# A change to a kernel

A Trainium2 kernel in Tile. Each change is traced through the code before it is run; then its result is given, and at the end why.

## The inputs

From the reference program:

~~~python
D_MODEL = 1024
BATCH = 1
SEQ = 1024
DEPTH = 2
HEAD_DIM = 64
ROPE_THETA = 10000.0
Q_BLOCK = 128
NORM_EPS = 1e-6
NEG_INF = -1e30
BIG = 1e30
NSA_HEADS = 8
NSA_GROUPS = 2
NSA_HPG = NSA_HEADS // NSA_GROUPS
CMP_BLOCK = 32
CMP_STRIDE = 16
SEL_BLOCK = 64
SEL_TOPK = 16
WINDOW = 512
NSA_Q_CHUNK = 64
DIFF_HEADS = 4
DIFF_VDIM = 2 * HEAD_DIM
SB_HEADS = D_MODEL // HEAD_DIM
SB_WIDTH = SB_HEADS * HEAD_DIM
FFN_HIDDEN = -(-(8 * D_MODEL) // (3 * 256)) * 256
NSA_Q_W = NSA_HEADS * HEAD_DIM
NSA_KV_W = NSA_GROUPS * HEAD_DIM
NSA_GATE_W = 3 * NSA_HEADS
DIFF_QK_W = DIFF_HEADS * 2 * HEAD_DIM
DIFF_V_W = DIFF_HEADS * DIFF_VDIM
EVEN_SIZES = (NSA_Q_W, NSA_KV_W, NSA_KV_W, NSA_KV_W, NSA_KV_W, NSA_KV_W, NSA_KV_W,
              NSA_GATE_W, DIFF_QK_W, DIFF_QK_W, DIFF_V_W)
EVEN_IN = sum(EVEN_SIZES)
EVEN_OUT = NSA_HEADS * HEAD_DIM + DIFF_HEADS * DIFF_VDIM
N_EVEN = (DEPTH + 1) // 2
N_ODD = DEPTH // 2
kernel_name = "nsa_diff_stickbreaking_hybrid"
def setup_inputs(seed: int = 0) -> dict:
    key = jax.random.key(seed)
    ks = jax.random.split(key, 24)
    d = D_MODEL
    return {
        "x": _nrm(ks[0], (BATCH, SEQ, d), 1.0),
        "norm_mix": 1.0 + _nrm(ks[1], (DEPTH, d), 0.02),
        "norm_ffn": 1.0 + _nrm(ks[2], (DEPTH, d), 0.02),
        "norm_final": 1.0 + _nrm(ks[3], (d,), 0.02),
        "even_w_in": _nrm(ks[4], (N_EVEN, d, EVEN_IN), d ** -0.5),
        "even_w_out": _nrm(ks[5], (N_EVEN, EVEN_OUT, d), EVEN_OUT ** -0.5),
        "cmp_pos_k": _nrm(ks[6], (N_EVEN, CMP_BLOCK, HEAD_DIM), 0.3),
        "cmp_w_k": _nrm(ks[7], (N_EVEN, CMP_BLOCK * HEAD_DIM, HEAD_DIM), (CMP_BLOCK * HEAD_DIM) ** -0.5),
        "cmp_pos_v": _nrm(ks[8], (N_EVEN, CMP_BLOCK, HEAD_DIM), 0.3),
        "cmp_w_v": _nrm(ks[9], (N_EVEN, CMP_BLOCK * HEAD_DIM, HEAD_DIM), (CMP_BLOCK * HEAD_DIM) ** -0.5),
        "diff_lq1": _nrm(ks[10], (N_EVEN, HEAD_DIM), 0.1),
        "diff_lk1": _nrm(ks[11], (N_EVEN, HEAD_DIM), 0.1),
        "diff_lq2": _nrm(ks[12], (N_EVEN, HEAD_DIM), 0.1),
        "diff_lk2": _nrm(ks[13], (N_EVEN, HEAD_DIM), 0.1),
        "diff_subln": 1.0 + _nrm(ks[14], (N_EVEN, DIFF_VDIM), 0.02),
        "odd_w_in": _nrm(ks[15], (N_ODD, d, 3 * SB_WIDTH), d ** -0.5),
        "odd_w_out": _nrm(ks[16], (N_ODD, SB_WIDTH, d), SB_WIDTH ** -0.5),
        "ffn_w_gate": _nrm(ks[17], (DEPTH, d, FFN_HIDDEN), d ** -0.5),
        "ffn_w_up": _nrm(ks[18], (DEPTH, d, FFN_HIDDEN), d ** -0.5),
        "ffn_w_down": _nrm(ks[19], (DEPTH, FFN_HIDDEN, d), FFN_HIDDEN ** -0.5),
    }
def setup_inputs(seed=0):
    import zlib
    import numpy as np
    out = dict(_drawn_inputs(seed))
    spreads = {}
    factors = {'norm_ffn': 3.044,
     'norm_final': 3.002,
     'cmp_pos_k': 8.0,
     'diff_lq1': 8.0,
     'diff_subln': 4.751}
    for name, (base, spread) in spreads.items():
        noise = np.random.default_rng([zlib.crc32(name.encode()), seed]).standard_normal(out[name].shape)
        drawn = base * np.exp(spread * noise) if base else spread * noise
        out[name] = __import__('jax').numpy.asarray(drawn.astype(out[name].dtype))
    for name, factor in factors.items():
        out[name] = (out[name] * factor).astype(out[name].dtype)
    return out
~~~

## The kernel

This version passes the check below.

~~~python
import math
from contextlib import ExitStack
import numpy as np
import concourse.bass as bass
import concourse.tile as tile
from concourse import mybir
from concourse.masks import make_identity
from concourse._compat import with_exitstack
F32 = mybir.dt.float32
F32R = mybir.dt.float32r
BF16 = mybir.dt.bfloat16
AF = mybir.ActivationFunctionType
ALU = mybir.AluOpType
AX = mybir.AxisListType
PSUM = bass.MemoryType.PSUM
DRAM = bass.MemoryType.DRAM
S = 1024
D = 1024
NT = S // 128
KT = D // 128
FH = 2816
HT = FH // 128
EPS = 1e-6
NEG = -1e30
LAM_INIT = 0.8 - 0.6 * math.exp(-0.3 * 0)
SCALE = 64 ** -0.5
NQ0, KC0, VC0, KS0, VS0, KW0, VW0, GL0, DQ0, DK0, DV0 = (
    0, 512, 640, 768, 896, 1024, 1152, 1280, 1304, 1816, 2328)
@with_exitstack
def trunk(ctx: ExitStack, tc: tile.TileContext, x, norm_mix, norm_ffn, norm_final,
          even_w_in, even_w_out, cmp_pos_k, cmp_w_k, cmp_pos_v, cmp_w_v,
          diff_lq1, diff_lk1, diff_lq2, diff_lk2, diff_subln,
          odd_w_in, odd_w_out, ffn_w_gate, ffn_w_up, ffn_w_down, rope_tab, out):
    nc = tc.nc
    x_d = x[0]
    out_d = out[0]
    cp = ctx.enter_context(tc.tile_pool(name="cp", bufs=1))
    hp = ctx.enter_context(tc.tile_pool(name="hp", bufs=1))
    wp = ctx.enter_context(tc.tile_pool(name="wp", bufs=3))
    ps = ctx.enter_context(tc.tile_pool(name="ps", bufs=2, space=PSUM))
    dp = ctx.enter_context(tc.tile_pool(name="dp", bufs=1, space=DRAM))
    def pool(name, bufs):
        return tc.tile_pool(name=name, bufs=bufs, reuse_waits="tile")
    def ps_s(name):
        return ps.tile([128, 2, 512], F32, name=name, tag="s", bufs=2)
    def ps_t(name):
        return ps.tile([128, 512], F32, name=name, tag="t", bufs=2)
    def ps_o(name):
        return ps.tile([128, 512], F32, name=name, tag="o", bufs=1)
    def ps_pj(name):
        return ps.tile([128, 512], F32, name=name, tag="pj", bufs=1)
    ident = cp.tile([128, 128], F32, name="ident")
    make_identity(nc, ident)
    ident_r = cp.tile([128, 128], F32R, name="ident_r")
    nc.vector.tensor_copy(ident_r, ident)
    ident_b = cp.tile([128, 128], BF16, name="ident_b")
    nc.vector.tensor_copy(ident_b, ident)
    zero = cp.tile([128, 128], F32, name="zero")
    nc.vector.memset(zero, 0.0)
    def mask_tile(name, pattern, base, cmul, op, shape):
        m = cp.tile(shape, BF16, name=name)
        nc.gpsimd.memset(m, 0.0)
        nc.gpsimd.affine_select(m, m, pattern=pattern, compare_op=op, fill=NEG,
                                base=base, channel_multiplier=cmul)
        return m
    m_causal = mask_tile("m_causal", [[-1, 128]], 0, 1, ALU.is_ge, [128, 128])
    m_strict = mask_tile("m_strict", [[-1, 128]], -1, 1, ALU.is_ge, [128, 128])
    m_far = mask_tile("m_far", [[1, 128]], -1, -1, ALU.is_ge, [128, 128])
    def load_w(src, row0, nkt, segs, name, lo_eng=None, wpool=None):
        n = sum(w for _, w in segs)
        kpu = min(nkt, 1024 // n)
        units = []
        for k0 in range(0, nkt, kpu):
            kn = min(kpu, nkt - k0)
            raw = wp.tile([128, 1024], F32, name=f"{name}r{k0}", tag="raw", bufs=2)
            rv = raw[:, :kn * n].rearrange("p (k n) -> p k n", n=n)
            c = 0
            for off, w in segs:
                nc.sync.dma_start(
                    rv[:, :, c:c + w],
                    src[row0 + k0 * 128:row0 + (k0 + kn) * 128, off:off + w]
                    .rearrange("(k p) n -> p k n", p=128))
                c += w
            hi = (wpool or wp).tile([128, 1024], F32R, name=f"{name}h{k0}", tag="whi")
            lo = (wpool or wp).tile([128, 1024], F32R, name=f"{name}l{k0}", tag="wlo")
            nc.gpsimd.tensor_scalar(hi[:, :kn * n], raw[:, :kn * n], 1.0, 1.0,
                                    op0=ALU.mult, op1=ALU.mult)
            (lo_eng or nc.vector).tensor_tensor(lo[:, :kn * n], raw[:, :kn * n],
                                    hi[:, :kn * n].bitcast(F32), op=ALU.subtract)
            units.append((hi, lo))
        def at(kt):
            hi, lo = units[kt // kpu]
            j = (kt % kpu) * n
            return hi[:, j:j + n], lo[:, j:j + n]
        return at
    def mm3(o, a, b, start, stop):
        nc.tensor.matmul(o, a[0], b[0], start=start, stop=False)
        nc.tensor.matmul(o, a[0], b[1], start=False, stop=False)
        nc.tensor.matmul(o, a[1], b[0], start=False, stop=stop)
    def new_h(name):
        return [(hp.tile([128, KT, 512], F32R, name=f"{name}h{f}", tag=f"hTh{f}"),
                 hp.tile([128, KT, 512], F32R, name=f"{name}l{f}", tag=f"hTl{f}"))
                for f in range(2)]
    def h_tok(h, kt, tt):
        hi, lo = h[tt // 4]
        c = (tt % 4) * 128
        return hi[:, kt, c:c + 128], lo[:, kt, c:c + 128]
    def h_half(h, kt, f):
        return h[f][0][:, kt, :], h[f][1][:, kt, :]
    def alt(pf, i):
        return pf[i % len(pf)] if pf else None
    def proj_tok(h, tt, w, n, name, p=None):
        o = ps_pj(name) if p is None else p(name)
        for kt in range(KT):
            mm3(o[:, :n], h_tok(h, kt, tt), w(kt), kt == 0, kt == KT - 1)
        return o
    mhalf = cp.tile([128, 1], F32, name="mhalf")
    nc.vector.memset(mhalf, -0.5)
    def rstd_of(sp, ss, n, name):
        v = sp.tile([128, 1], F32, name=f"{name}v", tag="rsv", bufs=4)
        nc.vector.tensor_scalar(v, ss, 1.0 / n, EPS, op0=ALU.mult, op1=ALU.add)
        r = sp.tile([128, 1], F32, name=f"{name}r", tag="rsr", bufs=4)
        nc.gpsimd.tensor_tensor(r, v, mhalf, op=ALU.pow)
        return r
    def load_gain(sp, row, name):
        g = sp.tile([128, D], F32, name=name, tag="gain", bufs=1)
        nc.sync.dma_start(g, row.partition_broadcast(128))
        return g
    def norm_tile(sp, xt, gain, name):
        y = sp.tile([128, D], F32, name=f"{name}y", tag="ny", bufs=2)
        ss = sp.tile([128, 1], F32, name=f"{name}ss", tag="nss", bufs=4)
        nc.scalar.activation(y, xt, AF.Square, accum_out=ss)
        r = rstd_of(sp, ss, D, name)
        nc.vector.scalar_tensor_tensor(y, xt, r, gain, op0=ALU.mult, op1=ALU.mult)
        return y
    def put_h(h, y, tt, name):
        for b in range(2):
            t = ps_t(f"{name}t{b}")
            tv = t.rearrange("p (k c) -> p k c", c=128)
            for k in range(4):
                nc.tensor.transpose(tv[:, k, :], y[:, (b * 4 + k) * 128:(b * 4 + k + 1) * 128], ident)
            hi, lo = h[tt // 4]
            c = (tt % 4) * 128
            hs = hi[:, b * 4:b * 4 + 4, c:c + 128]
            nc.scalar.copy(hs, tv)
            nc.vector.tensor_tensor(lo[:, b * 4:b * 4 + 4, c:c + 128], tv, hs.bitcast(F32),
                                    op=ALU.subtract)
    def qk(s, qs, kst, k0, nk, masks):
        if nk <= 512:
            banks = [(0, 0, nk)]
        else:
            banks = [(0, 0, nk // 2), (1, nk // 2, nk // 2)]
        for b, off, n in banks:
            here = [(mo - off, m) for mo, m in masks if off <= mo < off + n]
            nn = max(n, 192)
            for i in range(2):
                nc.tensor.matmul(s[:, b, :nn], qs[i], kst[:, k0 + off:k0 + off + nn],
                                 start=i == 0, stop=(i == 1 and not here))
            for i, (mo, m) in enumerate(here):
                nc.tensor.matmul(s[:, b, mo:mo + 128], ident_b, m, start=False,
                                 stop=i == len(here) - 1)
        if nk <= 512:
            return s[:, 0, :nk]
        return s[:, :, :nk // 2]
    def like(p, sv, c0, nk):
        v = p[:, c0:c0 + nk]
        return v if len(sv.shape) == 2 else v.rearrange("p (b n) -> p b n", b=2)
    def softmax(sm, sv, pv, name, clamp=False):
        nmx = sm.tile([128, 1], F32, name=f"{name}m", tag="nmx", bufs=8)
        nc.vector.tensor_reduce(nmx, sv, axis=AX.X if len(sv.shape) == 2 else AX.XY,
                                op=ALU.max, negate=True)
        if clamp:
            nc.vector.tensor_scalar_min(nmx, nmx, 1e29)
        rs = sm.tile([128, 1], F32, name=f"{name}s", tag="rs", bufs=8)
        nc.scalar.activation(pv, sv, AF.Exp, bias=nmx, accum_out=rs)
        if clamp:
            nc.vector.tensor_scalar_max(rs, rs, 1e-30)
        r = sm.tile([128, 1], F32, name=f"{name}r", tag="rr", bufs=8)
        nc.vector.reciprocal(r, rs)
        return rs, r
    def run_segments(segs):
        pend = []
        lags = (0, 1, 3, 4)
        def push(u):
            pend.append(u)
            for st, lag in enumerate(lags):
                if len(pend) > lag and pend[-1 - lag] and pend[-1 - lag][st]:
                    pend[-1 - lag][st]()
        for units, fills in segs:
            work = [g for f in fills for g in [f]]
            n = sum(9 for _ in work)
            taken = 0
            def step():
                while work:
                    try:
                        next(work[0])
                        return True
                    except StopIteration:
                        work.pop(0)
                return False
            for i, u in enumerate(units):
                push(u)
                want = -(-n * (i + 1) // max(1, len(units)))
                while taken < want and step():
                    taken += 1
            while step():
                pass
        for _ in range(max(lags)):
            push(None)
    oT_d = dp.tile([KT, 128, S], F32, name="oT_d")
    def even_attention():
        ap = ctxA.enter_context(pool("ap", 2))
        sm = ctxA.enter_context(pool("smA", 4))
        sub = ap.tile([128, 128], F32, name="sub", bufs=1)
        nlam = ap.tile([128, 1], F32, name="nlam", bufs=1)
        h = new_h("ha")
        with pool("na", 2) as np_:
            gain = load_gain(np_, norm_mix[0], "gainA")
            for tt in range(NT):
                xt = np_.tile([128, D], F32, name=f"xa{tt}", tag="xa", bufs=3)
                nc.sync.dma_start(xt, x_d[tt * 128:(tt + 1) * 128, :])
                put_h(h, norm_tile(np_, xt, gain, f"na{tt}"), tt, f"pa{tt}")
        rope = ap.tile([128, NT, 160], F32, name="rope", bufs=1)
        nc.sync.dma_start(rope, rope_tab.rearrange("(t p) c -> p t c", p=128))
        gates = ap.tile([128, NT, 24], F32, name="gates", bufs=1)
        m_cmp = ap.tile([128, NT, 128], BF16, name="m_cmp", bufs=1)
        nc.gpsimd.memset(m_cmp, 0.0)
        nc.gpsimd.affine_select(m_cmp, m_cmp, pattern=[[128, NT], [-16, 128]],
                                compare_op=ALU.is_ge, fill=NEG, base=-31, channel_multiplier=1)
        w_in = even_w_in[0]
        def rope_on(src, n, tt, dst, name, scaled=False):
            nh = n // 64
            t1 = ap.tile([128, 256], F32, name=f"{name}t1", tag="rt1", bufs=1)
            t2 = ap.tile([128, 256], F32, name=f"{name}t2", tag="rt2", bufs=1)
            cc = rope[:, tt, None, 0:32].to_broadcast([128, 2 * nh, 32])
            ssn = rope[:, tt, None, 96:160] if scaled else rope[:, tt, None, 32:96]
            ssn = ssn.to_broadcast([128, nh, 64])
            t1v = t1[:, :n].rearrange("p (h d) -> p h d", d=32)
            sv = src.rearrange("p (h d) -> p h d", d=32)
            if scaled:
                nc.vector.scalar_tensor_tensor(t1v, sv, SCALE, cc, op0=ALU.mult, op1=ALU.mult)
            else:
                nc.vector.tensor_tensor(t1v, sv, cc, op=ALU.mult)
            nc.vector.tensor_tensor(
                t2[:, :n].rearrange("p (h t d) -> p h t d", t=2, d=32),
                src.rearrange("p (h t d) -> p h t d", t=2, d=32)[:, :, ::-1, :],
                ssn.rearrange("p h (t d) -> p h t d", t=2), op=ALU.mult)
            nc.gpsimd.tensor_tensor(dst, t1[:, :n], t2[:, :n], op=ALU.add)
        def q_chunk(c0, name, done, pf=None):
            w = load_w(w_in, 0, KT, [(c0, 256)], name, nc.gpsimd)
            q = ap.tile([128, NT, 256], F32, name=f"{name}qn", tag="qn", bufs=2)
            done(q)
            for tt in range(NT):
                o = proj_tok(h, tt, w, 256, f"{name}o{tt}", alt(pf, tt))
                rope_on(o[:, :256], 256, tt, q[:, tt, :], f"{name}_{tt}", True)
                yield
        def kv_chunk(segs, name, split_v, done, pf=None):
            w = load_w(w_in, 0, KT, segs, name, nc.gpsimd)
            ks = [ap.tile([128, S], F32R, name=f"{name}k{i}", tag="K", bufs=4) for i in range(2)]
            if split_v:
                vs = [ap.tile([128, NT, 128], F32R, name=f"{name}v{i}", tag="V", bufs=4) for i in range(2)]
            else:
                vs = ap.tile([128, NT, 128], F32, name=f"{name}v", tag="V", bufs=4)
            done((ks, vs))
            khls = []
            def k_stack(tt):
                t = ps_t(f"{name}kt{tt}").bitcast(F32R)
                for i in range(2):
                    nc.tensor.transpose(t[:, i * 128:(i + 1) * 128],
                                        khls[tt][:, i].rearrange("p a d -> p (a d)"), ident_r)
                for i in range(2):
                    nc.scalar.copy(ks[i][:, tt * 128:(tt + 1) * 128], t[:, i * 128:(i + 1) * 128].bitcast(F32))
            for tt in range(NT):
                o = proj_tok(h, tt, w, 256, f"{name}o{tt}", alt(pf, tt))
                kr = ap.tile([128, 128], F32, name=f"{name}kr{tt}", tag="kr")
                rope_on(o[:, :128], 128, tt, kr, f"{name}_{tt}")
                khl = ap.tile([128, 2, 2, 64], F32R, name=f"{name}khl{tt}", tag="khl", bufs=3)
                khls.append(khl)
                kv = kr.rearrange("p (g d) -> p g d", d=64)
                nc.scalar.copy(khl[:, :, 0, :], kv)
                nc.vector.tensor_tensor(khl[:, :, 1, :], kv, khl[:, :, 0, :].bitcast(F32), op=ALU.subtract)
                if split_v:
                    for i in range(2):
                        src = o[:, 128 + i * 64:192 + i * 64]
                        nc.scalar.copy(vs[i][:, tt, 0:64], src)
                        nc.vector.tensor_tensor(vs[i][:, tt, 64:128], src,
                                                vs[i][:, tt, 0:64].bitcast(F32), op=ALU.subtract)
                else:
                    nc.scalar.copy(vs[:, tt, :], o[:, 128:256])
                if tt > 1:
                    k_stack(tt - 2)
                yield
            k_stack(NT - 2)
            k_stack(NT - 1)
            yield
        kcst = ap.tile([128, 2, 192], F32R, name="kcst", bufs=1)
        vcst = ap.tile([128, 2, 128], F32R, name="vcst", bufs=1)
        for g in range(2):
            nc.vector.tensor_copy(kcst[:, g, 64:192], zero)
            nc.vector.tensor_copy(vcst[64:128, g, :], zero[64:128, :])
        def compress():
            with pool("cm", 1) as cm:
                wk = cm.tile([128, 16, 64], F32, name="wk")
                wv = cm.tile([128, 16, 64], F32, name="wv")
                nc.sync.dma_start(wk, cmp_w_k[0].rearrange("(j p) c -> p j c", p=128))
                nc.sync.dma_start(wv, cmp_w_v[0].rearrange("(j p) c -> p j c", p=128))
                pos = cm.tile([16, 2, 128], F32, name="pos")
                nc.sync.dma_start(pos[:, 0, :], cmp_pos_k[0].rearrange("(j o) d -> j (o d)", o=2))
                nc.sync.dma_start(pos[:, 1, :], cmp_pos_v[0].rearrange("(j o) d -> j (o d)", o=2))
                posT = cm.tile([128, 2, 16], F32, name="posT")
                t = ps_t("posp")
                for i in range(2):
                    nc.tensor.transpose(t[:, i * 16:(i + 1) * 16], pos[:, i, :], ident[:16, :16])
                nc.vector.tensor_copy(posT, t[:, :32].rearrange("p (i j) -> p i j", i=2))
                w = load_w(w_in, 0, KT, [(KC0, 256), (GL0, 24)], "cg")
                nat = ap.tile([128, NT, 256], F32, name="cnat", tag="qn", bufs=2)
                for tt in range(NT):
                    o = proj_tok(h, tt, w, 280, f"cgo{tt}", alt((ps_pj, ps_o), tt))
                    rope_on(o[:, :128], 128, tt, nat[:, tt, :128], f"cg_{tt}")
                    nc.scalar.copy(nat[:, tt, 128:], o[:, 128:256])
                    nc.scalar.activation(gates[:, tt, :], o[:, 256:280], AF.Sigmoid)
                lam4 = cm.tile([128, 4, 64], F32, name="lam4", bufs=1)
                for i, a in enumerate((diff_lq1, diff_lk1, diff_lq2, diff_lk2)):
                    nc.sync.dma_start(lam4[:, i, :], a[0].partition_broadcast(128))
                lamp = cm.tile([128, 2, 64], F32, name="lamp", bufs=1)
                nc.vector.tensor_tensor(lamp, lam4[:, 0::2, :], lam4[:, 1::2, :], op=ALU.mult)
                lam2 = cm.tile([128, 2], F32, name="lam2", bufs=1)
                nc.vector.tensor_reduce(lam2, lamp, axis=AX.X, op=ALU.add)
                nc.scalar.activation(lam2, lam2, AF.Exp)
                nc.vector.scalar_tensor_tensor(nlam, lam2[:, 1:2], -LAM_INIT, lam2[:, 0:1],
                                               op0=ALU.add, op1=ALU.subtract)
                nc.sync.dma_start(sub, diff_subln[0].partition_broadcast(128))
                nc.vector.tensor_scalar_mul(sub, sub, 1.0 - LAM_INIT)
                for i, wc in enumerate((wk, wv)):
                    a2 = cm.tile([128, 2, S], F32, name=f"a2{i}", tag="a2")
                    for f in range(2):
                        t = ps_t(f"a2t{i}{f}")
                        for k in range(4):
                            nc.tensor.transpose(t[:, k * 128:(k + 1) * 128],
                                                nat[:, f * 4 + k, i * 128:(i + 1) * 128], ident)
                        for g in range(2):
                            sl = slice(g * 64, (g + 1) * 64)
                            nc.scalar.copy(a2[0:64, g, f * 512:(f + 1) * 512], t[sl, :])
                            c = 1 - f
                            nc.vector.tensor_copy(a2[64:128, g, f * 512 - 1 + c:(f + 1) * 512 - 1], t[sl, c:])
                    xx = cm.tile([128, 16, 2, 64], F32, name=f"xx{i}")
                    nc.vector.memset(xx[:, :, :, 63:64], 0.0)
                    for j in range(16):
                        nc.vector.tensor_scalar_add(
                            xx[:, j, :, 0:63], a2[:, :, 2 * j:2 * j + 16 * 62 + 1:16],
                            posT[:, i, j:j + 1])
                    oc = ps_t(f"cmp{i}")
                    for j in range(16):
                        nc.tensor.matmul(oc[:64, :128], wc[:, j, :],
                                         xx[:, j].rearrange("p g n -> p (g n)"),
                                         start=j == 0, stop=j == 15)
                    ov = oc[:64, :128].rearrange("p (g n) -> p g n", g=2)
                    if i == 0:
                        nc.scalar.copy(kcst[0:64, :, 0:64], ov)
                        nc.vector.tensor_tensor(kcst[64:128, :, 0:64], ov,
                                                kcst[0:64, :, 0:64].bitcast(F32), op=ALU.subtract)
                    else:
                        vt = cm.tile([64, 128], F32, name="vcT")
                        nc.scalar.copy(vt, oc[:64, :128])
                        for g in range(2):
                            t = ps_t(f"vct{g}")
                            nc.tensor.transpose(t[:64, :64], vt[:, g * 64:(g + 1) * 64], ident[:64, :64])
                            nc.scalar.copy(vcst[0:64, g, 0:64], t[:64, :64])
                            nc.vector.tensor_tensor(vcst[0:64, g, 64:128], t[:64, :64],
                                                    vcst[0:64, g, 0:64].bitcast(F32), op=ALU.subtract)
        def q_stack(q, qb, p, name):
            ap = at_
            src = q[:, qb, p * 128:(p + 1) * 128].rearrange("p (h d) -> p h d", d=64)
            src = src[:, :, None, :].to_broadcast([128, 2, 2, 64])
            qh = ap.tile([128, 2, 2, 64], F32R, name=f"{name}qh", tag="qh")
            ql = ap.tile([128, 2, 2, 64], F32R, name=f"{name}ql", tag="ql")
            nc.gpsimd.tensor_scalar(qh, src, 1.0, 1.0, op0=ALU.mult, op1=ALU.mult)
            nc.gpsimd.tensor_tensor(ql, src, qh.bitcast(F32), op=ALU.subtract)
            t = ps_t(f"{name}qt").bitcast(F32R)
            for i in range(2):
                for j, qq in enumerate((qh, ql)):
                    nc.tensor.transpose(t[:, (i * 2 + j) * 128:(i * 2 + j + 1) * 128],
                                        qq[:, i].rearrange("p a d -> p (a d)"), ident_r)
            st = ap.tile([128, 2, 2, 128], F32R, name=f"{name}qs", tag="qs")
            nc.scalar.copy(st, t.bitcast(F32).rearrange("p (i j c) -> p i j c", i=2, j=2))
            return [(st[:, i, 0, :], st[:, i, 1, :]) for i in range(2)]
        def pv2(o, ptiles, blocks, first, last, name):
            ap = at_
            n = len(blocks)
            for b in range(0, n, 2):
                bl = blocks[b:b + 2]
                w = 256 * len(bl)
                t = ps_t(f"{name}pt{b}")
                for j, (c0, _) in enumerate(bl):
                    for i in range(2):
                        nc.tensor.transpose(t[:, (2 * j + i) * 128:(2 * j + i + 1) * 128],
                                            ptiles[i][:, c0:c0 + 128], ident)
                ph = ap.tile([128, 512], F32R, name=f"{name}ph{b}", tag="pth")
                pl = ap.tile([128, 512], F32R, name=f"{name}pl{b}", tag="ptl")
                nc.scalar.copy(ph[:, :w], t[:, :w])
                nc.vector.tensor_tensor(pl[:, :w], t[:, :w], ph[:, :w].bitcast(F32), op=ALU.subtract)
                for j, (_, v) in enumerate(bl):
                    for k, pp in enumerate((ph, pl)):
                        nc.tensor.matmul(o, v, pp[:, j * 256:(j + 1) * 256],
                                         start=first and b + j == 0 and k == 0,
                                         stop=last and b + j == n - 1 and k == 1)
        def nsa_units(g, q, ks, vs, kw, vw):
            ap = at_
            def unit(qb, p, box, sel):
                nm = f"n{g}{qb}{p}" + ("s" if sel else "w")
                kb0 = 0 if sel else max(0, qb - 4)
                nk = (qb - kb0 + 1) * 128
                heads = [g * 4 + 2 * p + i for i in range(2)]
                pts = []
                def s0():
                    if not sel:
                        box["qs"] = q_stack(q(), qb, p, nm)
                def s1():
                    qs = box["qs"]
                    kst = (ks if sel else kw)()
                    for i in range(2):
                        s = ps_s(f"{nm}{i}")
                        masks = [(nk - 128, m_causal)]
                        if not sel and qb >= 4:
                            masks.append((0, m_far))
                        sv = qk(s, qs[i], kst, kb0 * 128, nk, masks)
                        if not sel:
                            c0 = 320 if nk > 512 else 0
                            for j in range(2):
                                nc.tensor.matmul(s[:, 1, c0:c0 + 192], qs[i][j], kcst[:, g, :],
                                                 start=j == 0, stop=False)
                            nc.tensor.matmul(s[:, 1, c0:c0 + 128], ident_b, m_cmp[:, qb, :],
                                             start=False, stop=True)
                        pt = ap.tile([128, S], F32, name=f"{nm}p{i}", tag="P", bufs=6)
                        gi = heads[i] * 3
                        _, r = softmax(sm, sv, like(pt, sv, 0, nk), f"{nm}{i}")
                        gc = gates[:, qb, gi + 1:gi + 2] if sel else gates[:, qb, gi + 2:gi + 3]
                        nc.gpsimd.tensor_scalar(pt[:, :nk], pt[:, :nk], r, gc, op0=ALU.mult, op1=ALU.mult)
                        if not sel:
                            _, rc = softmax(sm, s[:, 1, c0:c0 + 128], pt[:, 640:768], f"{nm}c{i}", clamp=qb == 0)
                            nc.gpsimd.tensor_scalar(pt[:, 640:768], pt[:, 640:768], rc, gates[:, qb, gi:gi + 1],
                                                    op0=ALU.mult, op1=ALU.mult)
                        pts.append(pt)
                def s2():
                    v = (vs if sel else vw)()
                    blocks = [(k * 128, v[:, kb0 + k, :]) for k in range(nk // 128)]
                    if not sel:
                        blocks.append((640, vcst[:, g, :]))
                        box["o"] = ps_o(f"{nm}o")[:, :256]
                    o = box["o"]
                    pv2(o, pts, blocks, not sel, sel, nm)
                    if sel:
                        tmp = ap.tile([64, 256], F32, name=f"{nm}ot", tag="otmp", bufs=1)
                        nc.scalar.copy(tmp, o[64:128, :])
                        os_ = ap.tile([128, 128], F32, name=f"{nm}os", tag="ost")
                        for i in range(2):
                            nc.vector.tensor_tensor(os_[i * 64:(i + 1) * 64, :], o[0:64, i * 128:(i + 1) * 128],
                                                    tmp[:, i * 128:(i + 1) * 128], op=ALU.add)
                        nc.sync.dma_start(oT_d[g * 2 + p, :, qb * 128:(qb + 1) * 128], os_)
                return s0, s1, s2, None
            out_ = []
            for qb in range(NT):
                for p in range(2):
                    box = {}
                    out_.append(unit(qb, p, box, False))
                    out_.append(unit(qb, p, box, True))
            return out_
        def diff_units(hd, q, k, v):
            ap = at_
            def unit(qb):
                nm = f"d{hd}{qb}"
                nk = (qb + 1) * 128
                box = {}
                def s0():
                    box["qs"] = q_stack(q(), qb, hd % 2, nm)
                def s1():
                    qs = box["qs"]
                    pts, sums, recs = [], [], []
                    for m in range(2):
                        s = ps_s(f"{nm}s{m}")
                        sv = qk(s, qs[m], k()[m], 0, nk, [(nk - 128, m_causal)])
                        pt = ap.tile([128, S], F32, name=f"{nm}p{m}", tag="P", bufs=6)
                        rs, r = softmax(sm, sv, like(pt, sv, 0, nk), f"{nm}{m}")
                        pts.append(pt)
                        sums.append(rs)
                        recs.append(r)
                    c2 = sm.tile([128, 1], F32, name=f"{nm}c2", tag="c2")
                    nc.vector.scalar_tensor_tensor(c2, recs[1], nlam, sums[0], op0=ALU.mult, op1=ALU.mult)
                    nc.vector.scalar_tensor_tensor(pts[0][:, :nk], pts[1][:, :nk], c2, pts[0][:, :nk],
                                                   op0=ALU.mult, op1=ALU.add)
                    box["p"], box["r"] = pts[0], recs[0]
                def s2():
                    p0, vv = box["p"], v()
                    o = ps_o(f"{nm}o")[:, :128]
                    for b in range(0, qb + 1, 4):
                        nb = min(4, qb + 1 - b)
                        t = ps_t(f"{nm}pt{b}")
                        for j in range(nb):
                            nc.tensor.transpose(t[:, j * 128:(j + 1) * 128],
                                                p0[:, (b + j) * 128:(b + j + 1) * 128], ident)
                        pt = ap.tile([128, 512], F32, name=f"{nm}pT{b}", tag="pth")
                        nc.scalar.copy(pt[:, :nb * 128], t[:, :nb * 128])
                        for j in range(nb):
                            nc.tensor.matmul(o, pt[:, j * 128:(j + 1) * 128], vv[:, b + j, :],
                                             start=b + j == 0, stop=b + j == qb)
                    on = ap.tile([128, 128], F32, name=f"{nm}on", tag="on")
                    ss = sm.tile([128, 1], F32, name=f"{nm}ss", tag="dss")
                    nc.scalar.activation(on, o, AF.Square, scale=box["r"], accum_out=ss)
                    rst = rstd_of(sm, ss, 128, nm)
                    c1 = sm.tile([128, 1], F32, name=f"{nm}c1", tag="c1")
                    nc.vector.tensor_tensor(c1, rst, box["r"], op=ALU.mult)
                    nc.vector.scalar_tensor_tensor(on, o, c1, sub, op0=ALU.mult, op1=ALU.mult)
                    box["on"] = on
                def s3():
                    t = ps_t(f"{nm}ot")
                    nc.tensor.transpose(t[:, :128], box["on"], ident)
                    os_ = ap.tile([128, 128], F32, name=f"{nm}os", tag="ost")
                    nc.scalar.copy(os_, t[:, :128])
                    nc.sync.dma_start(oT_d[4 + hd, :, qb * 128:(qb + 1) * 128], os_)
                return s0, s1, s2, s3
            return [unit(qb) for qb in range(NT)]
        compress()
        at_ = ctxA.enter_context(pool("at", 2))
        st = {}
        def fill_q(key, c0, pf=None):
            return q_chunk(c0, key, lambda v: st.__setitem__(key, v), pf)
        def fill_kv(key, segs, split_v, pf=None):
            return kv_chunk(segs, key, split_v, lambda v: st.__setitem__(key, v), pf)
        def fill_d(hd):
            return fill_kv(f"dk{hd}", [(DK0 + hd * 128, 128), (DV0 + hd * 128, 128)], False)
        def nsa(g):
            return nsa_units(g, lambda: st[f"q{g}"], lambda: st["ks"][0][g], lambda: st["ks"][1][g],
                             lambda: st["kw"][0][g], lambda: st["kw"][1][g])
        def diff(hd):
            return diff_units(hd, lambda: st[f"dq{hd // 2 * 2}"], lambda: st[f"dk{hd}"][0],
                              lambda: st[f"dk{hd}"][1])
        run_segments([
            ([], [fill_kv("ks", [(KS0, 256)], True, (ps_pj, ps_o)), fill_kv("kw", [(KW0, 256)], True, (ps_pj, ps_o)),
                 fill_q("q0", NQ0, (ps_pj, ps_o))]),
            (nsa(0), [fill_q("q1", NQ0 + 256)]),
            (nsa(1), [fill_q("dq0", DQ0), fill_d(0)]),
            (diff(0), [fill_d(1)]),
            (diff(1), [fill_q("dq2", DQ0 + 256), fill_d(2)]),
            (diff(2), [fill_d(3)]),
            (diff(3), []),
        ])
    def out_proj(o_dram, w_src, res, xs, name):
        h = new_h(name)
        for tt in range(NT):
            nc.sync.dma_start(xs[tt], res[tt * 128:(tt + 1) * 128, :])
        for kt in range(KT):
            raw = wp.tile([128, S], F32, name=f"{name}r{kt}", tag="raw", bufs=2)
            nsp = 1 if kt < KT - 1 else 4
            for i in range(nsp):
                w = S // nsp
                nc.sync.dma_start(raw[:, i * w:(i + 1) * w], o_dram[kt, :, i * w:(i + 1) * w])
            for i in range(max(2, nsp)):
                w = S // max(2, nsp)
                hi, lo = h[i * w // 512]
                c = i * w % 512
                src = raw[:, i * w:(i + 1) * w]
                nc.scalar.copy(hi[:, kt, c:c + w], src)
                nc.vector.tensor_tensor(lo[:, kt, c:c + w], src, hi[:, kt, c:c + w].bitcast(F32),
                                        op=ALU.subtract)
        for c in range(4):
            w = load_w(w_src, 0, KT, [(c * 256, 256)], f"{name}w{c}")
            for tt in range(NT):
                o = proj_tok(h, tt, w, 256, f"{name}o{c}{tt}", alt((ps_t, ps_pj, ps_t), tt))
                xv = xs[tt][:, c * 256:(c + 1) * 256]
                nc.vector.tensor_tensor(xv, o[:, :256], xv, op=ALU.add)
    def ffn(layer, o_dram, w_out, res, name, last):
        with pool(f"{name}fx", 1) as fx:
            xs = [fx.tile([128, D], F32, name=f"{name}x{tt}") for tt in range(NT)]
            out_proj(o_dram, w_out, res, xs, f"o{name}")
            ffn_body(layer, xs, name, last)
    def ffn_body(layer, xs, name, last):
        h = new_h(name)
        with pool(f"{name}fn", 2) as fn:
            gain = load_gain(fn, norm_ffn[layer], f"{name}g")
            for tt in range(NT):
                put_h(h, norm_tile(fn, xs[tt], gain, f"{name}n{tt}"), tt, f"{name}p{tt}")
        with pool(f"{name}fp", 2) as fp, pool(f"{name}wd", 3) as wd:
            acts = {}
            def gate_up(i):
                wg = load_w(ffn_w_gate[layer], 0, KT, [(i * 128, 128)], f"{name}g{i}")
                wu = load_w(ffn_w_up[layer], 0, KT, [(i * 128, 128)], f"{name}u{i}")
                ah = fp.tile([128, S], F32R, name=f"{name}ah{i}", tag="ah", bufs=5)
                al = fp.tile([128, S], F32R, name=f"{name}al{i}", tag="al", bufs=5)
                for f in range(2):
                    s = ps_s(f"{name}s{i}{f}")
                    for j, w in enumerate((wg, wu)):
                        for kt in range(KT):
                            mm3(s[:, j, :], w(kt), h_half(h, kt, f), kt == 0, kt == KT - 1)
                    a = fp.tile([128, 512], F32, name=f"{name}a{i}{f}", tag="fa")
                    nc.scalar.activation(a, s[:, 0, :], AF.Silu)
                    nc.vector.tensor_tensor(a, a, s[:, 1, :], op=ALU.mult)
                    sl = slice(f * 512, (f + 1) * 512)
                    nc.gpsimd.tensor_scalar(ah[:, sl], a, 1.0, 1.0, op0=ALU.mult, op1=ALU.mult)
                    nc.vector.tensor_tensor(al[:, sl], a, ah[:, sl].bitcast(F32), op=ALU.subtract)
                acts[i] = (ah, al)
            def down(grp):
                for c in range(2):
                    w = load_w(ffn_w_down[layer], grp[0] * 128, len(grp), [(c * 512, 512)],
                               f"{name}d{grp[0]}{c}", wpool=wd)
                    for tt in range(NT):
                        o = ps_t(f"{name}o{grp[0]}{c}{tt}")
                        for j, i in enumerate(grp):
                            ah, al = acts[i]
                            sl = slice(tt * 128, (tt + 1) * 128)
                            mm3(o, (ah[:, sl], al[:, sl]), w(j), j == 0, j == len(grp) - 1)
                        xv = xs[tt][:, c * 512:(c + 1) * 512]
                        nc.vector.tensor_tensor(xv, o, xv, op=ALU.add)
                for i in grp:
                    del acts[i]
            sizes = [4, 4, 4, 4, 3, 3]
            groups, i = [], 0
            for n in sizes:
                groups.append(list(range(i, i + n)))
                i += n
            done = 0
            for gi, grp in enumerate(groups):
                want = min(HT, grp[-1] + 2)
                while done < want:
                    gate_up(done)
                    done += 1
                down(grp)
        with pool(f"{name}fl", 2) as fl:
            last(fl, xs)
    o2T_d = dp.tile([KT, 128, S], F32, name="o2T_d")
    x2_d = dp.tile([S, D], F32, name="x2_d")
    def sb_attention(h):
        w_in = odd_w_in[0]
        with pool("sa", 2) as sa:
            vbox, qbox = {}, {}
            def v_chunk(i, pf=None):
                w = load_w(w_in, 0, KT, [(2 * D + i * 256, 256)], f"sv{i}", nc.gpsimd)
                vs = [sa.tile([128, NT, 2, 128], F32R, name=f"sv{i}{j}", tag="V", bufs=3) for j in range(2)]
                vbox[2 * i], vbox[2 * i + 1] = vs
                for tt in range(NT):
                    o = proj_tok(h, tt, w, 256, f"svo{i}{tt}", alt(pf, tt))
                    for j in range(2):
                        src = o[:, j * 128:(j + 1) * 128].rearrange("p (h d) -> p h d", d=64)
                        nc.scalar.copy(vs[j][:, tt, :, 0:64], src)
                        nc.vector.tensor_tensor(vs[j][:, tt, :, 64:128], src,
                                                vs[j][:, tt, :, 0:64].bitcast(F32), op=ALU.subtract)
                    yield
            def qk_chunk(i, pf=None):
                st = []
                for hh in range(2):
                    st.append([sa.tile([128, S], F32R, name=f"sq{i}{hh}{j}", tag=f"st{j}", bufs=3)
                               for j in range(3)])
                qbox[i] = st
                for j, c0 in enumerate((0, D)):
                    w = load_w(w_in, 0, KT, [(c0 + i * 128, 128)], f"sqk{i}{j}", nc.gpsimd)
                    for f in range(2):
                        o = (alt(pf, f) or ps_pj)(f"sqo{i}{j}{f}")
                        for kt in range(KT):
                            mm3(o, w(kt), h_half(h, kt, f), kt == 0, kt == KT - 1)
                            if kt == 3:
                                yield
                        hi = sa.tile([128, 512], F32R, name=f"sqh{i}{j}{f}", tag="sqh", bufs=1)
                        lo = sa.tile([128, 512], F32R, name=f"sql{i}{j}{f}", tag="sql", bufs=1)
                        if j == 0:
                            nc.scalar.mul(hi, o, SCALE)
                            nc.vector.scalar_tensor_tensor(lo, o, SCALE, hi.bitcast(F32),
                                                           op0=ALU.mult, op1=ALU.subtract)
                        else:
                            nc.scalar.copy(hi, o)
                            nc.vector.tensor_tensor(lo, o, hi.bitcast(F32), op=ALU.subtract)
                        sl = slice(f * 512, (f + 1) * 512)
                        for hh in range(2):
                            pr = slice(hh * 64, (hh + 1) * 64)
                            if j == 0:
                                parts = [(q, half, src) for q, src in enumerate((hi, lo)) for half in range(2)]
                            else:
                                parts = [(2, 0, hi), (2, 1, lo)]
                            for q, half, src in parts:
                                nc.sync.dma_start(st[hh][q][half * 64:(half + 1) * 64, sl].bitcast(F32),
                                                  src[pr, :].bitcast(F32))
                        yield
            def unit(i, hh, c):
                nm = f"b{i}{hh}{c}"
                pts = []
                def s1():
                    q1, q2, kst = qbox[i][hh]
                    for qb in (2 * c, 2 * c + 1):
                        nk = (qb + 1) * 128
                        s = ps_s(f"{nm}s{qb}")
                        qsl = slice(qb * 128, (qb + 1) * 128)
                        sv = qk(s, (q1[:, qsl], q2[:, qsl]), kst, 0, nk, [(nk - 128, m_strict)])
                        e = sa.tile([128, S], F32, name=f"{nm}e{qb}", tag="E", bufs=6)
                        m = sa.tile([128, S], F32, name=f"{nm}m{qb}", tag="M", bufs=2)
                        nc.scalar.activation(like(m, sv, 0, nk), sv, AF.Sigmoid, scale=-1.0)
                        nc.scalar.activation(like(e, sv, 0, nk), sv, AF.Sigmoid)
                        mr = m[:, :nk][:, ::-1]
                        nc.vector.tensor_tensor_scan(mr, mr, zc[:, :1].to_broadcast([128, nk]), 1.0,
                                                     op0=ALU.mult, op1=ALU.add)
                        nc.vector.tensor_tensor(e[:, :nk - 1], e[:, :nk - 1], m[:, 1:nk], op=ALU.mult)
                        pts.append(e)
                def s2():
                    v = vbox[i]
                    o = ps_o(f"{nm}o")[:, :256]
                    nb = 2 * c + 2
                    for b in range(0, nb, 2):
                        t = ps_t(f"{nm}t{b}")
                        tv = t.rearrange("p (j c) -> p j c", j=2)
                        lastb = b == nb - 2
                        for j in range(2):
                            for k in range(2):
                                if lastb and j == 1 and k == 0:
                                    continue
                                nc.tensor.transpose(tv[:, j, k * 128:(k + 1) * 128],
                                                    pts[k][:, (b + j) * 128:(b + j + 1) * 128], ident)
                        w = 256 if lastb else 512
                        ph = sa.tile([128, 512], F32R, name=f"{nm}ph{b}", tag="pth")
                        pl = sa.tile([128, 512], F32R, name=f"{nm}pl{b}", tag="ptl")
                        nc.scalar.copy(ph[:, :w], t[:, :w])
                        nc.vector.tensor_tensor(pl[:, :w], t[:, :w], ph[:, :w].bitcast(F32), op=ALU.subtract)
                        if lastb:
                            pd = sa.tile([128, 128], F32, name=f"{nm}pd{b}", tag="ptd", bufs=1)
                            nc.scalar.copy(pd, t[:, 384:512])
                        for j in range(1 if lastb else 2):
                            for k, pp in enumerate((ph, pl)):
                                nc.tensor.matmul(o, v[:, b + j, hh, :], pp[:, j * 256:(j + 1) * 256],
                                                 start=b + j == 0 and k == 0, stop=False)
                        if lastb:
                            nc.tensor.matmul(o[:, 128:256], v[:, b + 1, hh, :].bitcast(F32), pd,
                                             start=False, stop=True)
                    tmp = sa.tile([64, 256], F32, name=f"{nm}ot", tag="otmp")
                    nc.scalar.copy(tmp, o[64:128, :])
                    nc.vector.tensor_tensor(tmp, o[0:64, :], tmp, op=ALU.add)
                    nc.sync.dma_start(o2T_d[i, hh * 64:(hh + 1) * 64, c * 256:(c + 1) * 256], tmp)
                return None, s1, s2, None
            zc = sa.tile([128, 1], F32, name="zc", bufs=1)
            nc.vector.memset(zc, 0.0)
            segs = [([], [v_chunk(0, (ps_pj, ps_o)), qk_chunk(0, (ps_pj, ps_o))])]
            for i in range(8):
                fills = []
                if i < 7:
                    fills.append(qk_chunk(i + 1))
                    if i % 2 == 1:
                        fills.insert(0, v_chunk((i + 1) // 2))
                segs.append(([unit(i, hh, c) for hh in range(2) for c in range(NT // 2)], fills))
            run_segments(segs)
    with ExitStack() as ctxA:
        even_attention()
    hbox = []
    def mid(fp, xs):
        gain = load_gain(fp, norm_mix[1], "gainC")
        h = new_h("hc")
        for tt in range(NT):
            nc.sync.dma_start(x2_d[tt * 128:(tt + 1) * 128, :], xs[tt])
            put_h(h, norm_tile(fp, xs[tt], gain, f"nc{tt}"), tt, f"pc{tt}")
        hbox.append(h)
    def fin(fp, xs):
        gain = load_gain(fp, norm_final, "gainF")
        for tt in range(NT):
            y = norm_tile(fp, xs[tt], gain, f"nf{tt}")
            nc.sync.dma_start(out_d[tt * 128:(tt + 1) * 128, :], y)
    ffn(0, oT_d, even_w_out[0], x_d, "f0", mid)
    sb_attention(hbox[0])
    ffn(1, o2T_d, odd_w_out[0], x2_d, "f1", fin)
_INS = ["x", "norm_mix", "norm_ffn", "norm_final", "even_w_in", "even_w_out",
        "cmp_pos_k", "cmp_w_k", "cmp_pos_v", "cmp_w_v",
        "diff_lq1", "diff_lk1", "diff_lq2", "diff_lk2", "diff_subln",
        "odd_w_in", "odd_w_out", "ffn_w_gate", "ffn_w_up", "ffn_w_down"]
def _rope_table():
    inv = (1.0 / (np.float32(10000.0) ** (np.arange(0, 64, 2, dtype=np.float32) / np.float32(64)))).astype(np.float32)
    ang = np.arange(S, dtype=np.float32)[:, None] * inv[None, :]
    c, s = np.cos(ang), np.sin(ang)
    return np.ascontiguousarray(np.concatenate([c, -s, s, -s * np.float32(SCALE), s * np.float32(SCALE)], axis=1).astype(np.float32))
def kernel(**inputs):
    import concourse.bacc as _bacc
    from concourse.bass_utils import run_bass_kernel_spmd as _run
    nc = _bacc.Bacc("TRN2", target_bir_lowering=False, num_devices=1)
    arrays, args = {}, []
    for name in _INS:
        a = np.ascontiguousarray(inputs[name])
        arrays[f"in_{name}_dram"] = a
        args.append(nc.dram_tensor(f"in_{name}_dram", a.shape, mybir.dt.from_np(a.dtype), kind="ExternalInput").ap())
    a = _rope_table()
    arrays["in_rope_dram"] = a
    args.append(nc.dram_tensor("in_rope_dram", a.shape, mybir.dt.from_np(a.dtype), kind="ExternalInput").ap())
    args.append(nc.dram_tensor("out_0_dram", (1, S, D), F32, kind="ExternalOutput").ap())
    with tile.TileContext(nc, schedule_with_timeline_sim=True) as tc:
        trunk(tc, *args)
    r = _run(nc, [arrays], core_ids=[0])
    return r.results[0]["out_0_dram"]
~~~

## The check

Each version is built for the chip and then run in the instruction-level simulator with its race detector on. The run must end, and the outputs must be finite and agree with the reference within bounds. A version can fail by a data race, a semaphore race, a deadlock, NaN or inf, wrong values, a read of memory that it has not written, or a refusal by the build. The simulator fills memory that was never written with NaN and refuses most reads of bytes that still belong to an earlier tile. Tile gives a tile its slot at its first write; tiles of one tag take their slots in the order in which the code first writes them, while other ready work may be reordered; a deadlock over slots is found when the kernel is built.

## Change 1, to the kernel above

~~~diff
--- before.py
+++ after.py
@@ -44,11 +44,11 @@
     def ps_s(name):
         return ps.tile([128, 2, 512], F32, name=name, tag="s", bufs=2)
     def ps_t(name):
-        return ps.tile([128, 512], F32, name=name, tag="t", bufs=2)
+        return ps.tile([128, 512], F32, name=name, tag="t", bufs=3)
     def ps_o(name):
         return ps.tile([128, 512], F32, name=name, tag="o", bufs=1)
     def ps_pj(name):
-        return ps.tile([128, 512], F32, name=name, tag="pj", bufs=1)
+        return ps.tile([128, 512], F32, name=name, tag="t", bufs=3)
     ident = cp.tile([128, 128], F32, name="ident")
     make_identity(nc, ident)
     ident_r = cp.tile([128, 128], F32R, name="ident_r")
~~~

### Trace

1. The diff, hunk by hunk.
 - `ps_t`: tag "t" goes from bufs=2 to bufs=3.
 - `ps_pj`: tag "pj" (bufs=1) goes away; the projection tiles now take tag "t" with bufs=3. Users: `proj_tok` by default, `qk_chunk`, and the `alt(...)` tuples. Shape [128, 512] F32, one bank, is unchanged.

2. PSUM space. Tag s: 2 slots of 2 banks = 4; t: 3; o: 1. The total is 8 banks of 8, as before (4+2+1+1). Shape and dtype match for both users of "t". This closes.

3. Accumulation groups. A projection tile still owns a whole bank, and `start=kt == 0` clears only that bank. `qk_chunk` yields at `kt == 3` with its group open, but no other live tile shares its bank. Closed by one bank per slot.

4. What changes is ordering. Projection tiles formerly queued only among themselves; now they and the transposes share one first-write order. Question: can three projection tiles hold all of "t" while their release needs a later "t" tile?

5. Even phase. `kv_chunk` needs K and V slots, 4 each. ks and kw take all four K slots. In segment nsa(1), fill dq0 comes first, then dk0; its two K tiles can use ks[0] and kw[0], whose last reader is s1 of nsa(0)'s last unit, issued at the first push of nsa(1), before the fill. dk1 runs in diff(0) and takes ks[1] and kw[1]; their last s1 is at that segment's first push, again before the fill. dk0's single V tile needs one of group 0's two V slots, whose last s2 is at push 2 of nsa(1); dq0's eight tiles occupy the early steps, so dk0 starts well after. No cycle is seen here.

6. Odd phase, `qk_chunk`. st{j} has bufs=3, two tiles per chunk. Chunk i+1's second tile waits for chunk i's hh=0 tile, read by s1 of units 0..3. In a segment with only this fill, n=9 gives want = 2, 3, 4, 5... The j=0, f=1 projection can sit in a "t" slot waiting for sqh (bufs=1). s1 of unit 3 needs E slots (bufs=6) freed by s2 of unit 0, whose "t" tile precedes the j=1, f=0 projection. Slots come from a free pool, so two others circulate. This one closes.

7. Odd phase, `v_chunk(1)`. It is inserted first in segment i=1 (`fills.insert(0, v_chunk((i + 1) // 2))`). V has bufs=3: chunk 0 makes V0 and V1 (vbox[0], vbox[1]); chunk 1 makes V2 and V3. V2 takes the third slot. V3 needs V0 or V1. V1 serves segment 1, so V0 is the earlier one to be freed.

8. V0's readers are `v = vbox[i]` in s2 of segment 0's units u0..u7. `pend` carries across segments, and s2 has lag 3. So segment 1's push 0 issues s2 of u5, push 1 issues s2 of u6, push 2 issues s2 of u7. V0 cannot be released before u7's s2.

9. Fill steps after push 0: two fills give n=18, 8 units, want = ceil(18·1/8) = 3. Each `v_chunk` step traces one tt: `o = proj_tok(h, tt, w, 256, ...)`, with pf None, hence `ps_pj`, now tag "t". So svo1 tt=0, 1, 2 are first written as three consecutive "t" tiles, all before u6's `t = ps_t(f"{nm}t{b}")`.

10. Release of svo1 tt=0 needs `nc.scalar.copy(vs[j][:, tt, :, 0:64], src)` for j=1, the first write of V3. That waits for V0, hence for s2 of u6 (hh=1, c=2, three "t" tiles) and u7 (four). Tiles tt=1 and tt=2 also wait on j=1 writes to V3. All three slots are held, and u6's first "t" tile cannot be written until one frees.

11. Can reordering escape? First writes within a tag keep code order, so u6's transposes cannot overtake the three projections. Using V1 for V3 is no way out: V1's readers are later still. The cycle is svo1 → V3 → V0 → s2 of u6 → "t" → svo1. Before the change, svo1 tt=0 held only pj and tt=1 waited for it, while u6 and u7 drew on a separate "t" tag.

12. Remaining uses: `out_proj` with `alt((ps_t, ps_pj, ps_t), tt)` releases each tile through the add into `xs`, with no cycle. `compress` consumes its projections into nat and gates, the roped columns by way of `t1` and `t2`.

13. Forecast: space and values hold, but the slot cycle in segment 1 of `sb_attention` follows from the code order and not from timing. The build should report a deadlock over slots before any simulation.

Verdict before the run: it deadlocks (chance of passing: 5 in 100).

### Result

The version deadlocked.

~~~text
DeadlockException: Deadlock detected!
Tile sqk21h0_17910 (needed by I-17912, InstTensorScalarPtr from kernel.py::86) is waiting for a slot of tag 'whi' of pool 'wp' (bufs=3); all of that tag's slots are held by sqk20h0_17711, sv1h0_17276, sv1h4_17282.
Tile sqk31r0_18423 (needed by I-18424, InstDMACopy from kernel.py::79) is waiting for a slot of tag 'raw' of pool 'wp' (bufs=2); all of that tag's slots are held by sqk21r0_17908, sqk30r0_18160.
Tile sv11_17287 (needed by I-17315, InstTensorCopy from kernel.py::643) is waiting for a slot of tag 'V' of pool 'sa' (bufs=3); all of that tag's slots are held by sv00_16349, sv01_16350, sv10_17286.
Tile b101e2_17501 (needed by I-17504, InstActivation from kernel.py::694) is waiting for a slot of tag 'E' of pool 'sa' (bufs=6); all of that tag's slots are held by b012e4_17183, b012e5_17195, b013e6_17225, b013e7_17237, b100e0_17379, b100e1_17389.
Tile b012t0_17396 (needed by I-17397, InstMatmult from kernel.py::712) is waiting for a slot of tag 't' of pool 'ps' (bufs=3); all of that tag's slots are held by svo10_17288, svo11_17317, svo12_17346.
Tile b102s4_17632 (needed by I-17633, InstMatmult from kernel.py::157) is waiting for a slot of tag 's' of pool 'ps' (bufs=2); all of that tag's slots are held by b101s2_17497, b101s3_17507.
If the tiles on a line above must be live at the same time, raise bufs= for their tag or give some of them another tag.
  line 785, in kernel: with tile.TileContext(nc, schedule_with_timeline_sim=True) as tc:
~~~

## Trying a fix

Steps 7 to 11 found this fault. On the 't' line svo10, svo11 and svo12 hold all 3 slots while b012t0 waits; on the 'V' line sv11 waits behind sv00, sv01 and sv10. The 'whi', 'raw', 'E' and 's' lines wait alongside; the repair must delay the projections.

~~~diff
--- before.py
+++ after.py
@@ -741,4 +741,5 @@
                     if i % 2 == 1:
                         fills.insert(0, v_chunk((i + 1) // 2))
+                        fills.insert(0, iter(range(7)))
                 segs.append(([unit(i, hh, c) for hh in range(2) for c in range(NT // 2)], fills))
             run_segments(segs)
~~~

With three fills n=27, so want is 4, 7, 11, 14, 17. Seven idle steps cover pushes 0 and 1; the first V projection follows push 2, where u7's s2 is traced, so V0's readers all precede V3. The next chunk's second st tile is written at push 4, after s1 of unit 3. Space is unchanged; the risk is a cycle in a later segment, which the same counts argue against. Chance of passing: 90 in 100.

The patched version passed the check.

The pass confirms that placing `v_chunk` after u7's s2 cures the deadlock without touching the merged tag or its 3 slots; the patched version was not run on a chip. "the repair must delay the projections" is too strong: in the code, a tag of their own for `v_chunk`'s projections would also break the cycle, though all 8 banks are in use, so some tag, such as "t" with its third slot, would have to give back a bank. The patch gives up V projections during pushes 0 and 1 of segments 1, 3 and 5; whether fewer than seven idle steps would do was not run.

## Why change 1 failed

The deciding rule is that tiles of one tag are first written in code order, which the check's description gives. Before the change, the projections of `v_chunk` had tag "pj" (bufs=1) to themselves in these segments, apart from `qk_chunk`. A projection blocked there held up only later "pj" tiles, while the transposes of s2 drained through "t" and freed the V slot.

On a chip. The build stops while the instructions are being ordered, so no program exists and nothing reaches a chip.

The trace in hindsight. Steps 7 to 11 decided it: their chain matches the message, and their counts (18, 3 steps, three and four transpose tiles) hold. Step 4 is false in "Projection tiles formerly queued only among themselves": `alt((ps_t, ps_pj, ps_t), tt)` already drew two of three from "t", and `alt((ps_pj, ps_o), tt)` drew half from "o". The conclusion does not rest on it, since `v_chunk(1)` passes no pf. The failed build settles that reordering gives no escape. The patched version passed with the merged tag in place, so the uses in steps 5, 6 and 12 closed no cycle in the order that it gives them; none was run separately.

To carry over. When two tags are merged, take each tile whose release writes another bounded tag, and check whether that write waits on a later tile of the merged tag. Count how many such tiles are first written before it, against bufs.
